# A change to a kernel

A Trainium2 kernel in raw Bass. Each change is traced through the code before it is run; then its result is given, and at the end why.

## The inputs

From the reference program:

~~~python
D_MODEL = 1024
BATCH = 1
SEQ = 512
DEPTH = 2
CTX_LEN = 256
GRID_W = 64
BLOCK = 128
WINDOW = 128
ROPE_BASE = 10000.0
EPS = 1e-6
N_MOD = 6
D_FF = 4 * D_MODEL
A_HEADS = 4
A_HEAD_DIM = D_MODEL // 8
A_WIDTH = A_HEADS * A_HEAD_DIM
A_GATES = 4 * A_HEADS
B_HEADS = 8
B_KV_HEADS = 2
B_HEAD_DIM = D_MODEL // 16
B_WIDTH = B_HEADS * B_HEAD_DIM
B_KV_WIDTH = B_KV_HEADS * B_HEAD_DIM
AB_IN = 4 * A_WIDTH + A_GATES + B_WIDTH + 2 * B_KV_WIDTH
AB_OUT = A_WIDTH + B_WIDTH
C_HEADS = 8
C_KV_HEADS = 2
C_HEAD_DIM = D_MODEL // 8
C_WIDTH = C_HEADS * C_HEAD_DIM
C_KV_WIDTH = C_KV_HEADS * C_HEAD_DIM
C_IN = C_WIDTH + 2 * C_KV_WIDTH
D_MIX = D_MODEL
HEAD_DIM = 64
A_WIDTH_2 = A_HEADS * HEAD_DIM
A_CHUNK = 128
B_DK = 64
B_DV = 64
B_WIDTH_2 = B_HEADS * B_DV
B_CONV = 4
B_CHUNK = 64
C_HEADS_2 = 4
C_DK = 32
C_DV = 64
C_KEY = C_HEADS_2 * C_DK
C_WIDTH_2 = C_HEADS_2 * C_DV
C_RANK = 16
C_TAU = 16.0
C_CHUNK = 64
D_FF_2 = 2816
ALPHA = (2.0 * DEPTH) ** 0.25
EPS_2 = 1e-5
def setup_inputs(seed=0):
    out = dict(first_inputs(seed))
    for name, value in second_inputs(seed + 1).items():
        if name != "x":
            out[name + "_2"] = value
    return out
def setup_inputs(seed=0):
    import zlib
    import numpy as np
    out = dict(_drawn_inputs(seed))
    spreads = {}
    factors = {'norm1_g': 3.129,
     'mlstm_norm_g': 8.0,
     'swa_q_norm_g': 8.0,
     'swa_k_norm_g': 8.0,
     'swa_sink': 8.0,
     'c_q_norm_g': 8.0,
     'c_k_norm_g': 8.0,
     'sgu_ln_g_2': 8.0,
     'sgu_ln_b_2': 57.543,
     'sgu_b_2': 3.502,
     'gdn_norm_g_2': 2.838,
     'gla_gate_b_2': 8.0,
     'gla_norm_g_2': 5.131}
    for name, (base, spread) in spreads.items():
        noise = np.random.default_rng([zlib.crc32(name.encode()), seed]).standard_normal(out[name].shape)
        drawn = base * np.exp(spread * noise) if base else spread * noise
        out[name] = __import__('jax').numpy.asarray(drawn.astype(out[name].dtype))
    for name, factor in factors.items():
        out[name] = (out[name] * factor).astype(out[name].dtype)
    return out
~~~

## The kernel

This version passes the check below. Parts that the changes do not touch are left out, as marked.

~~~python
from contextlib import ExitStack
import numpy as np
import concourse.bass as bass
from concourse import mybir
F32 = mybir.dt.float32
F32R = mybir.dt.float32r
ALU = mybir.AluOpType
ACT = mybir.ActivationFunctionType
AX = mybir.AxisListType.X
P = 128
D = 1024
KD = D // P
# ... lines 13 to 40 left out
FIRST = [("dup0", 128), ("dup1", 128), ("self", 512), ("selb", 512),
         ("cos64", 512), ("sin64", 512), ("cos128", 512), ("sin128", 512)]
SECOND = [("m_ge", 128), ("sel", 1024), ("selp", 512), ("m_gla", 128), ("bd_gla", 256),
          ("rs128", 512), ("rs64", 512)]
def offsets(names):
    at, out = 0, {}
# ... lines 47 to 51 left out
FIRST_AT, N_FIRST = offsets(FIRST)
SECOND_AT, N_SECOND = offsets(SECOND)
def consts():
    r, c = np.arange(P)[:, None], np.arange(P)[None, :]
    a = {}
    a["ident"] = (r == c)
    a["ones"] = np.ones((P, P))
    a["blk64"] = (r // 64 == c // 64)
    a["dup0"], a["dup1"] = (r == c % 64), (r == 64 + c % 64)
# ... lines 61 to 69 stand in the diff
    a["rs128"] = np.broadcast_to(t % 128 != 0, (P, 512))
    a["rs64"] = np.broadcast_to(t % 64 != 0, (P, 512))
    a["cos64"], a["sin64"] = rope_tables(64)
    a["cos128"], a["sin128"] = rope_tables(128)
    a["sin64"], a["sin128"] = np.where(r % 64 < 32, a["sin64"], -a["sin64"]), np.where(r < 64, a["sin128"], -a["sin128"])
    return [np.concatenate([np.asarray(a[n], np.float32) for n, _ in group], 1) for group in (SHARED, FIRST, SECOND)]
def rope_tables(head_dim):
    t = np.arange(SEQ)
    row, col = (t // 64).astype(np.float32), (t % 64).astype(np.float32)
    pairs = head_dim // 4
    inv = (np.float32(10000.0) ** (-np.arange(pairs, dtype=np.float32) / np.float32(pairs))).astype(np.float32)
    ang = np.concatenate([inv[:, None] * row[None], inv[:, None] * col[None]], 0)
    reps = P // ang.shape[0]
    return np.tile(np.cos(ang), (reps, 1)).astype(np.float32), np.tile(np.sin(ang), (reps, 1)).astype(np.float32)
def ftiles(w, cols, kt=KD):
    return [(w, k, c, P) for c in range(cols[0], cols[1], P) for k in range(kt)]
def down_tiles(w, rows):
    return [(w, k, c, P) for c in range(0, D, P) for k in range(rows[0], rows[1])]
# ... lines 88 to 104 left out
def stream():
# ... lines 106 to 117 left out
    for l in range(2):
        for f in ("f", None, "g"):
# ... lines 120 to 124 left out
            else:
                s += mlp_stream([f"{f}1_{l}", f"{f}3_{l}"], f"{f}2_{l}", FF2, PARTS[2], 2)
# ... lines 127 to 130 left out
class Signal:
    def __init__(self, sem):
        self.sem = sem
        self.seen = {}
    def at(self, who, k):
        return self.seen.get(who, 0) + k + 1
    def advance(self, who, n):
        self.seen[who] = self.seen.get(who, 0) + n
    def next(self, who, step=1):
        self.seen[who] = self.seen.get(who, 0) + step
        return self.seen[who]
class Out:
    def __init__(self, bank, ready, who, freed, reuse):
        self.bank, self.ready, self.who, self.freed, self.reuse = bank, ready, who, freed, reuse
class Banks:
# ... lines 146 to 148 left out
    def take(self, who):
        bank = self.first + self.n % (8 - self.first)
        self.n += 1
        self.done[who] += 1
        out = Out(bank, self.n, who, self.done[who], self.user[bank])
        self.user[bank] = (who, self.done[who])
        return out
def program(nc, xT_d, vec_d, shared_d, first_d, second_d, gup_d, sguw_d, sgub_d, crow_d, ada_d, w_d, out_d):
    with ExitStack() as ctx:
        def sb(name, cols):
            return ctx.enter_context(nc.sbuf_tensor(name, [P, cols], F32))
        def signal(name):
            return Signal(ctx.enter_context(nc.semaphore(name)))
        def with_rounded(name, shape):
            at = -(-nc.sbuf_base // 32) * 32
            return (ctx.enter_context(nc.sbuf_tensor(name, shape, F32)),
                    nc.alloc_sbuf_tensor_at(name + "_r", shape, F32R, offset=at))
        XH = ctx.enter_context(nc.sbuf_tensor("XH", [P, 2 * KD, TOK], F32))
        X, H = XH[:, 0:KD, :], XH[:, KD:2 * KD, :]
        H_r = nc.alloc_sbuf_tensor_at("H_r", [P, KD, TOK], F32R, offset=nc.sbuf_base - KD * TOK * 4)
        ring, ring_lo = with_rounded("ring", [P, RING, SLAB, P])
        ring_hi = ctx.enter_context(nc.sbuf_tensor("ring_hi", [P, RING, SLAB, P], F32R))
        ARENA = 24608
# ... lines 172 to 178 stand in the diff
        small = sb("small", 160)
        PS = ctx.enter_context(nc.psum_tensor("PS", [P, 8, 512], F32))
        def V(name, i=0, n=1):
            return vec[:, VOFF[name][0] + i:VOFF[name][0] + i + n]
        def C(name, i=0, n=P):
            if name in SHARED_AT:
                return con[:, SHARED_AT[name] + i:SHARED_AT[name] + i + n]
            at = FIRST_AT[name] if name in FIRST_AT else SECOND_AT[name]
            return con2[:, at + i:at + i + n]
        def area(at, *dims, of=arena):
            n = int(np.prod(dims))
            assert at + n <= ARENA, (at, n)
            a = of[:, at:at + n]
            if len(dims) == 2:
                return a.rearrange("p (a b) -> p a b", a=dims[0])
            if len(dims) == 3:
                return a.rearrange("p (a b c) -> p a b c", a=dims[0], b=dims[1])
            return a
# ... lines 197 to 229 left out
        def v_link(dve, ins):
            ins.then_inc(dve_step.sem, 1)
            dve.wait_ge(dve_step.sem, dve_step.next("dve"))
# ... lines 233 to 259 left out
        def high_up_to(act, slab):
            while Splits.high < min(slab, N_SLABS):
                n = Splits.high
                act.wait_ge(slab_loaded[n % RING].sem, 16 * (n // RING + 1))
                nc.scalar.activation(ring_hi[:, n % RING, :, :], ring[:, n % RING, :, :], ACT.Copy).then_inc(hi_ready.sem, 1)
                Splits.high += 1
        def split_up_to(dve, slab):
            while Splits.at < min(slab, N_SLABS):
# ... lines 268 to 270 left out
                nc.vector.tensor_tensor(ring_lo[:, slot, :, :], ring[:, slot, :, :], ring_hi[:, slot, :, :].bitcast(F32),
                                        ALU.subtract).then_inc(lo_ready.sem, 1)
                Splits.at += 1
        def sq_buf(t, m, lo, hi):
            if t["sums"] == "mean":
                return area(16384 + 512 * m, 512)
            return area(12288 + TOK * m, TOK)[:, lo:hi]
        def first_mean_pe(pe):
            pe.wait_ge(part_sum.sem, part_sum.next("pe"))
            pe.matmul(PS[:, 1, :], C("ones"), scratch[:], start=True, stop=True).then_inc(first_mean.sem, 1)
        def row_sums_pe(pe, t):
            if t["sums"] == "mean":
# ... lines 283 to 285 left out
                pe.matmul(PS[:, 1, :], C("ones"), scratch[:], start=True, stop=False)
# ... lines 287 to 300 left out
            tile_acc.advance("pe", (KD - 2) * n)
            tile_sq.advance("pe", KD * n)
        def squares_act(act, t):
# ... lines 304 to 306 left out
            if t["sums"] == "mean":
# ... lines 308 to 327 left out
        def sums_ahead_dve(dve, t):
# ... lines 329 to 333 left out
            if m == KD - 3:
# ... lines 335 to 337 left out
                nc.vector.tensor_scalar(mean[:], PS[:, 1, :], 2.0 / D, None, ALU.mult).then_inc(first_used.sem, 1)
                dve.wait_ge(first_used.sem, first_used.next("dve"))
                for k in range(m):
                    nc.vector.tensor_tensor(sq_buf(t, k, lo, hi), X[:, k, lo:hi], mean[:], ALU.subtract).then_inc(mean_used.sem, 1)
            if m == KD - 1:
                square_sums(dve, t, [KD - 2])
        def sums_dve(dve, t):
# ... lines 345 to 358 left out
            if m >= KD - 3:
                nc.vector.tensor_tensor(sq_buf(t, m, lo, hi), X[:, m, lo:hi], mean[:], ALU.subtract).then_inc(mean_used.sem, 1)
# ... lines 361 to 422 left out
        def ada_half(dve, n):
# ... lines 424 to 428 left out
            def summed(s, out):
                at = ada_col(l, m, s) + half
                return nc.vector.scalar_tensor_tensor(out=out, in0=w, scalar=1.0, in1=silu_rows[s][:, 512 * half:512 * half + 512],
                                                      op0=ALU.mult, op1=ALU.mult, accum_out=small[:, at:at + 1])
            if l == 0 or m < ADA_FIRST:
                v_link(dve, summed(1, scratch[:]))
# ... lines 435 to 455 left out
        def gemm_evac(eng, who, tiles):
            for i, t in enumerate(tiles + [dict(late=None), dict(late=None)]):
# ... lines 458 to 461 left out
                if who == "act":
                    high_up_to(eng, t["last_slab"] + 3)
                    if "beside_act" in t:
                        t["beside_act"](eng)
                if who == "act" and "sums" in t:
                    squares_act(eng, t)
                if who == "dve":
# ... lines 469 to 473 left out
                    if "beside_dve" in t:
                        t["beside_dve"](eng)
                    if "sums" in t:
                        sums_ahead_dve(eng, t)
                for o, (lo, hi) in zip(t["outs"], t["segs"]):
                    if o.who == who:
                        eng.wait_ge(mm_done.sem, o.ready)
                        width = hi - lo if t["mode"] == "F" else t["n"] * P
                        t["ev"](eng, PS[:, o.bank, 0:width], lo, hi).then_inc(evac[who].sem, 1)
# ... lines 483 to 492 left out
        def ftile(rhs, segs, who, ev, kt=KD, post=None, late=None):
            return dict(mode="F", n=1, kt=kt, segs=segs, rhs=rhs, ev=ev, post=post, late=late, outs=[banks.take(who) for _ in segs],
                        last_slab=planned(kt))
        def ttile(rhs, toks, n, who, ev):
            return dict(mode="T", n=n, kt=KD, segs=[(P * t, P * t + P) for t in toks], rhs=rhs, ev=ev, post=None, late=None,
                        outs=[banks.take(who) for _ in toks], last_slab=planned(KD, n))
        XHI = area(18464, KD, TOK, of=arena_r)
        XHI2 = area(20480, KD, SEQ, of=arena_r)
# ... lines 501 to 513 left out
        def split_input(dve, src, second, k, lo, hi):
# ... lines 515 to 517 left out
            nc.vector.tensor_tensor(H_r[:, k, lo:hi], x, x_hi.bitcast(F32), ALU.subtract).then_inc(xlo_ready.sem, 1)
# ... lines 519 to 528 left out
        def copy_act(dst, scale=1.0):
            def ev(eng, ps, lo, hi):
                return nc.scalar.activation(dst(lo, hi), ps, ACT.Copy, scale=scale)
            return ev
        def copy_square(dst, sq):
            def ev(eng, ps, lo, hi):
                nc.scalar.activation(dst(lo, hi), ps, ACT.Copy)
# ... lines 536 to 538 left out
        def norm_beside(group, mat, scale, gain, rotate, turn):
            def pe_fn(pe):
                for j, (src, sq, o) in enumerate(group):
# ... lines 542 to 545 left out
                    bn_sum.advance("pe", 1)
            def act_fn(act):
# ... lines 548 to 551 left out
                for src, sq, o in group:
                    nc.scalar.activation(sq, sq, ACT.Exp, scale=-0.5).then_inc(bn_std.sem, 1)
# ... lines 554 to 561 left out
        def func_act(dst, func):
            def ev(eng, ps, lo, hi):
                return nc.scalar.activation(dst(lo, hi), ps, func)
            return ev
        def copy_dve(dst):
            def ev(eng, ps, lo, hi):
                return nc.vector.tensor_copy(dst(lo, hi), ps)
            return ev
        def rows_dve_to(pieces, first):
            def ev(eng, ps, lo, hi):
                for dst, at, n in pieces:
                    ins = nc.vector.tensor_copy(dst[0:n, lo - first:hi - first], ps[at:at + n])
                return ins
# ... lines 575 to 584 stand in the diff
        def root(i):
            return mean if i == 1 else rstd
        def norm_act(act, segs, eps, centred, affine):
            inverse_roots(act, segs, eps, centred)
            scaled_act(act, segs, affine)
# ... lines 590 to 596 left out
        def inverse_roots(act, segs, eps, centred):
            def log(i):
                lo, hi = segs[i]
                if centred:
                    return nc.scalar.activation(rstd[:], rstd[:], ACT.Ln, bias=V(eps))
                return nc.scalar.activation(root(i)[:, 0:hi - lo], PS[:, i, 0:hi - lo], ACT.Ln, bias=V(eps), scale=1.0 / D)
            def power(i):
                r = root(i)[:, 0:segs[i][1] - segs[i][0]]
                nc.scalar.activation(r, r, ACT.Exp, scale=-0.5).then_inc(std_ready.sem, 1)
            if centred:
                sum_ready.advance("act", 2)
# ... lines 608 to 645 left out
        def norm_dve(dve, segs, centred, last):
            def centre(k):
                (lo, hi), = segs
                return nc.vector.tensor_tensor(H[:, k, lo:hi], X[:, k, lo:hi], mean[:], ALU.subtract)
            if centred:
                dve.wait_ge(sum_ready.sem, sum_ready.next("dve"))
                v_link(dve, nc.vector.scalar_tensor_tensor(out=scratch[:], in0=PS[:, 1, :], scalar=1.0 / D, in1=ada_extra[:],
                                                           op0=ALU.mult, op1=ALU.subtract))
                v_link(dve, nc.vector.tensor_tensor(scratch[:], scratch[:], scratch[:], ALU.mult))
                dve.wait_ge(sum_ready.sem, sum_ready.next("dve"))
                nc.vector.scalar_tensor_tensor(out=rstd[:], in0=PS[:, 0, :], scalar=1.0 / D, in1=scratch[:],
                                               op0=ALU.mult, op1=ALU.subtract).then_inc(var_ready.sem, 1)
                v_link(dve, nc.vector.scalar_tensor_tensor(out=mean[:], in0=PS[:, 1, :], scalar=1.0 / D, in1=ada_extra[:],
# ... lines 659 to 662 left out
            else:
                sum_ready.advance("dve", len(segs))
# ... lines 665 to 700 left out
        def ada_act(act):
# ... lines 702 to 710 left out
            for i in range(N_ADA):
                act.wait_ge(ada_out.sem, i + 1)
                nc.scalar.activation(ada_rows[0:2, 512 * i:512 * i + 512], PS[0:2, 2 + i, :], ACT.Copy).then_inc(ada_row.sem, 1)
        def later_loads(act):
# ... lines 715 to 717 left out
            act.dma_start(con2[:, 0:FIRST_AT["cos128"]], first_d[:, 0:FIRST_AT["cos128"]]).then_inc(first_loaded.sem, 16)
# ... lines 719 to 760 left out
        def head_norm(items, at):
# ... lines 762 to 766 left out
            def act_fn(act):
                for g in range(0, len(items), per):
# ... lines 769 to 780 left out
                    for i in group:
                        r = rs[i % HRS][:, 0:width(items[i])]
                        nc.scalar.activation(r, r, ACT.Exp, scale=-0.5).then_inc(hn_std.sem, 1)
# ... lines 784 to 807 left out
        def attention(groups, scale, p_at, pt_at, by_diagonal):
# ... lines 809 to 897 left out
            def act_fn(act):
                for i in range(n + 4):
# ... lines 900 to 908 left out
                    if 2 <= i < n + 2:
# ... lines 910 to 917 left out
                        nc.scalar.activation(turned[gi % 2][:, 0:kt, j * P:j * P + P], src, ACT.Copy).then_inc(at_tc.sem, 1)
# ... lines 919 to 989 left out
        def split_hidden(h_hi, h, h_lo):
            def post(dve, o, lo, hi):
                dve.wait_ge(evac[o.who].sem, o.freed)
                v_link(dve, high_part(h_hi(lo, hi), h(lo, hi)))
                nc.vector.tensor_tensor(h_lo(lo, hi), h(lo, hi), h_hi(lo, hi).bitcast(F32), ALU.subtract).then_inc(hidden_ready.sem, 1)
# ... lines 995 to 1061 left out
        def gates_sum_dve(dve):
# ... lines 1063 to 1066 left out
            nc.vector.tensor_tensor(g_, g_, F_, ALU.subtract).then_inc(gate_rows.sem, 1)
# ... lines 1068 to 1101 left out
        def mlstm_pe(pe):
# ... lines 1103 to 1109 left out
            def spread(i):
                h, (lo, hi) = PASSES[i]
                if i >= 1:
                    pe.wait_ge(ml_e.sem, PASS_END[i - 1] + 1)
                for d, sel in enumerate(("self", "selb")):
                    ins = pe.matmul(PS[:, d, 0:hi - lo], C(sel, P * h)[0:64], G_[:, lo:hi], start=True, stop=True)
                ins.then_inc(ml_g.sem, 1)
# ... lines 1117 to 1120 left out
            for n, (i, s) in enumerate(STEPS):
# ... lines 1122 to 1129 left out
                for d in range(2):
                    a, b, _ = reach(d, s, lo, hi)
# ... lines 1132 to 1161 left out
        def mlstm_dve(dve):
# ... lines 1163 to 1191 left out
            for n, (i, s) in enumerate(STEPS):
# ... lines 1193 to 1197 left out
                for d in range(2):
                    a, b, _ = reach(d, s, lo, hi)
# ... lines 1200 to 1207 left out
        def mlstm_out_act(act):
            rs = small[:, 136:160]
            a_link(act, nc.scalar.activation(rs, rs, ACT.Ln, bias=V("eps1"), scale=1.0 / P))
            nc.scalar.activation(rs, rs, ACT.Exp, scale=-0.5).then_inc(mo_std.sem, 1)
# ... lines 1212 to 1228 left out
        def mlstm_out_dve(dve):
# ... lines 1230 to 1235 left out
            for h in range(4):
                rows = qa[:, h, :].rearrange("p (t c) -> p t c", c=P)
                nc.vector.tensor_tensor(rows, rows, row_sq[:, h, :].unsqueeze(2).to_broadcast([P, NT, P]), ALU.mult).then_inc(mo_ht.sem, 1)
# ... lines 1239 to 1241 left out
        def b_groups():
            out = []
            for blk in range(NT):
# ... lines 1245 to 1250 left out
                for kv in range(2):
                    heads = [4 * kv + j for j in range(4)]
                    half = [64 * (h % 2) for h in heads]
# ... lines 1254 to 1274 left out
        def c_plan():
# ... lines 1276 to 1286 left out
            for at, g in ((4, k_group(0)), (5, k_group(1)), (6, q_group(0)), (7, q_group(2)), (8, q_group(4))):
                t[at]["beside_pe"], t[at + 1]["beside_act"], t[at + 1]["beside_dve"] = g
            last_pe, t[10]["beside_act"], t[10]["beside_dve"] = q_group(6)
            t[10]["beside_pe_at"] = {3: last_pe}
            first_turn = t[5]["beside_dve"]
# ... lines 1292 to 1294 left out
            t[5]["beside_dve"] = first_dve
            return together(t, 4)
        def to_lat(dst):
            return lambda lo, hi: dst[:, lo - CTX:hi - CTX]
        def c_groups():
            out = []
            for blk in range(NLT):
                for kv in range(2):
                    def put(ps, kv=kv, blk=blk):
                        return nc.scalar.activation(H[:, 4 * kv:4 * kv + 4, CTX + blk * P:CTX + blk * P + P], ps, ACT.Copy)
# ... lines 1305 to 1309 left out
        qkv = area(2048, 12, 512)
        zp = area(8192, 4, 512)
        de, be = area(10240, 512), area(10752, 512)
# ... lines 1313 to 1320 left out
        def ffn_plans(l):
            n = FF2 // P // PARTS[2]
            h_hi, h, h_lo = area(0, n, SEQ, of=arena_r), area(n * SEQ, n, SEQ), area(n * SEQ, n, SEQ, of=arena_r)
            out = []
            banks.first = 2
            for q in range(PARTS[2]):
# ... lines 1327 to 1341 left out
                out += (together(up, 4) if q == 0 else up) + down_tiles(with_sums(down, "mean") if q == PARTS[2] - 1 else down, 1, n)
# ... lines 1343 to 1346 left out
        def conv_dve(l, i):
            t = CONV_ORDER[i]
            y, x = area(SC + 2048 + 512 * (i % 4), 512), qkv[:, t, :]
# ... lines 1350 to 1359 left out
        def conv_first_tap(l, i):
            t = CONV_ORDER[i]
            def ev(act, ps, lo, hi):
                nc.scalar.activation(qkv[:, t, :], ps, ACT.Copy)
                if i >= 4:
                    act.wait_ge(cv_done.sem, 12 * l + i - 3)
                return nc.scalar.activation(area(SC + 2048 + 512 * (i % 4), 512), ps, ACT.Copy, scale=V("conv", 48 * l + 36 + t))
            return ev
        def conv_act(i):
            def late(act):
                act.wait_ge(cv.sem, cv.next("act"))
                nc.scalar.activation(qkv[:, CONV_ORDER[i], :], area(SC + 2048 + 512 * (i % 4), 512), ACT.Silu).then_inc(cv_done.sem, 1)
# ... lines 1372 to 1374 left out
        def l2_squares_act(act, l, part):
# ... lines 1376 to 1378 left out
            for i in range(4):
                nc.scalar.activation(sq_l2[i], qkv[:, CONV_ORDER[4 * part + i], :], ACT.Square).then_inc(l2_sq.sem, 1)
# ... lines 1381 to 1386 left out
        def l2_roots_act(act):
# ... lines 1388 to 1391 left out
            for i in range(4):
                nc.scalar.activation(sq_l2[i], sq_l2[i], ACT.Exp, scale=-0.5).then_inc(l2_std.sem, 1)
        def l2_scale_dve(dve, part):
            for i in range(4):
                x = qkv[:, CONV_ORDER[4 * part + i], :]
                dve.wait_ge(l2_std.sem, l2_std.next("dve"))
                ins = nc.vector.scalar_tensor_tensor(out=x, in0=x, scalar=0.125 if part else 1.0, in1=sq_l2[i], op0=ALU.mult, op1=ALU.mult)
            ins.then_inc(l2_done.sem, 1)
        def in_plan(l):
            banks.first = 4
            t = [ftile(x_x, LAT, "dve", rows_dve_to([(be, 0, 8), (de, 32, 8), (gl, 64, 16)], CTX))]
# ... lines 1403 to 1409 left out
            gates = t[0]["outs"][0]
            t[7]["beside_act"] = lambda act: l2_squares_act(act, l, 0)
            t[7]["beside_pe"] = lambda pe: l2_sums_pe(pe, l, 0)
            t[8]["beside_act"] = lambda act: (gate_logs_act(act, l, gates), l2_roots_act(act))
            t[9]["beside_dve"] = lambda dve: (l2_scale_dve(dve, 0), gate_sums_dve(dve, l))
# ... lines 1415 to 1425 stand in the diff
        R4 = area(18944, 512)
        R4T = area(19456, 4, P)
        kbeta = area(19968, 4, 512)
        (gr_exp, gr_rows, gr_r4, gr_t, gr_tc, gr_k, gr_v, gr_kc) = (signal(n) for n in (
            "gdn_gate_exps", "gdn_row_args", "gdn_rows", "gdn_rows_turned", "gdn_rows_token_major", "gdn_keys_turned", "gdn_values_turned",
            "gdn_key_rows_weighted"))
        row0, row1 = rstd[0:8, :], mean[0:8, :]
        def gate_logs_act(act, l, gates):
            r = de[0:8]
            act.wait_ge(evac["dve"].sem, gates.freed)
            a_link(act, nc.scalar.activation(r, r, ACT.Identity, bias=V("dt_b", l)[0:8]))
            a_link(act, nc.scalar.activation(row0, r, ACT.Abs))
            nc.scalar.activation(small[0:8, 56:57], V("a_log", l)[0:8], ACT.Exp)
            a_link(act, nc.scalar.activation(row0, row0, ACT.Exp, scale=-1.0))
            nc.scalar.activation(row0, row0, ACT.Ln, bias=V("one")[0:8]).then_inc(gr_exp.sem, 1)
        def gate_sums_dve(dve, l):
            r = de[0:8]
            dve.wait_ge(small_loaded.sem, 64 + 48 * l)
            v_link(dve, nc.vector.memset(R4, 0.0))
            dve.wait_ge(gr_exp.sem, gr_exp.next("dve"))
            v_link(dve, nc.vector.scalar_tensor_tensor(out=row0, in0=r, scalar=0.0, in1=row0, op0=ALU.max, op1=ALU.add))
            v_link(dve, nc.vector.tensor_scalar(row0, row0, small[0:8, 56:57], -1.0, ALU.mult, ALU.mult))
            v_link(dve, nc.vector.tensor_tensor_scan(r, C("rs128", 0, 512)[0:8], row0, 0.0, ALU.mult, ALU.add))
            r3 = r.rearrange("p (c t) -> p c t", t=P)
            nc.vector.tensor_tensor(row1.rearrange("p (c t) -> p c t", t=P), r3[:, :, P - 1:P].to_broadcast([8, 4, P]), r3,
                                    ALU.subtract).then_inc(gr_rows.sem, 1)
        def gate_rows_act(act):
            act.wait_ge(gr_rows.sem, gr_rows.next("act"))
# ... lines 1454 to 1462 stand in the diff
        def turned_rows_act(act):
            act.wait_ge(gr_t.sem, gr_t.next("act"))
            nc.scalar.activation(R4T, PS[:, 0, :].rearrange("p (a b) -> p a b", a=4), ACT.Copy).then_inc(gr_tc.sem, 1)
        def turn(pe, n, first):
            for p in range(4):
                ins = pe.transpose(PS[:, n, P * p:P * p + P], qkv[:, first + p, P * n:P * n + P], C("ident"))
# ... lines 1469 to 1483 left out
        def key_rows_dve(dve, l):
            dve.wait_ge(l2_done.sem, 2 * l + 2)
            dve.wait_ge(gr_tc.sem, gr_tc.next("dve"))
            for n in range(4):
                dve.wait_ge(gr_k.sem, gr_k.next("dve"))
                nc.vector.tensor_tensor(heads_of(ktok[:, n, :]), heads_of(PS[:, n, :]), row_weights(n, 64), ALU.mult).then_inc(gr_kc.sem, 1)
# ... lines 1490 to 1493 left out
        def mix_plan():
# ... lines 1495 to 1500 left out
            tiles = with_sums([ftile(x_x, LAT, "dve", ev_for(m)) for m in range(KD)], "mean")
# ... lines 1502 to 1505 left out
        wsT = con2[:, N_SECOND:N_SECOND + 4 * P].rearrange("p (a b) -> p a b", a=4)
        bs_row = scratch
# ... lines 1508 to 1523 left out
        def units_pe(pe, l):
# ... lines 1525 to 1550 left out
            for h in range(4):
                o = 64 * (h % 2)
                for n in range(NLT):
                    dst = PS[o:o + 64, h // 2, P * n:P * n + P]
                    pe.matmul(dst, vt(n, slice(64 * h, 64 * h + 64)), wsT[:, h, :], start=True, stop=False)
                    ins = pe.matmul(dst, C("ones")[0:1, 0:64], bs_row[0:1, P * h:P * h + P], start=False, stop=True)
# ... lines 1557 to 1575 left out
        def units_act(act, l):
# ... lines 1577 to 1579 left out
            a_link(act, nc.scalar.activation(e1, e1, ACT.Exp, scale=-1.0))
# ... lines 1581 to 1586 left out
            a_link(act, nc.scalar.activation(rstd[:], PS[:, 1, :], ACT.Ln, bias=V("eps2"), scale=1.0 / 256))
            nc.scalar.activation(rstd[:], rstd[:], ACT.Exp, scale=-0.5).then_inc(sg_std.sem, 1)
            act.wait_ge(ga_cum.sem, ga_cum.next("act"))
            nc.scalar.activation(e1, bc, ACT.Exp)
            nc.scalar.activation(gtg, bc.rearrange("p (c t) -> p c t", t=64)[:, :, 63], ACT.Exp)
            nc.scalar.activation(e2, bc, ACT.Exp, scale=-1.0)
            nc.scalar.activation(kdec, kdec, ACT.Exp).then_inc(ga_exp.sem, 1)
            act.wait_ge(sg_t.sem, sg_t.next("act"))
            nc.scalar.activation(Y[:, 6, :], PS[:, 2, :], ACT.Copy)
            nc.scalar.activation(Y[:, 7, :], PS[:, 3, :], ACT.Copy).then_inc(sg_tc.sem, 1)
            act.wait_ge(ga_kt.sem, ga_kt.next("act"))
            nc.scalar.activation(kdt, PS[:, 5, :].rearrange("p (a b) -> p a b", a=4), ACT.Copy).then_inc(ga_ktc.sem, 1)
        def centre_v_dve(dve):
            dve.wait_ge(sg_z.sem, sg_z.next("dve"))
            v_link(dve, nc.vector.tensor_scalar(mean[:], PS[:, 0, :], 1.0 / 256, None, ALU.mult))
            for t in range(2):
                ins = nc.vector.tensor_tensor(vp_[:, t, :], vp_[:, t, :], mean[:], ALU.subtract)
# ... lines 1604 to 1607 left out
        def norm_v_dve(dve, l):
            dve.wait_ge(sg_mean.sem, sg_mean.next("dve"))
            dve.wait_ge(sg_std.sem, sg_std.next("dve"))
            for t in range(2):
                v_link(dve, nc.vector.tensor_tensor(vp_[:, t, :], vp_[:, t, :], rstd[:], ALU.mult))
# ... lines 1613 to 1618 left out
        def gla_decay_dve(dve):
            dve.wait_ge(ga_log.sem, ga_log.next("dve"))
            v_link(dve, nc.vector.scalar_tensor_tensor(out=bc, in0=bc, scalar=0.0, in1=e1, op0=ALU.min, op1=ALU.subtract))
# ... lines 1622 to 1624 left out
            nc.vector.tensor_tensor(kdec.rearrange("p (c t) -> p c t", t=64), b3[:, :, 63:64].to_broadcast([P, 8, 64]), b3,
                                    ALU.subtract).then_inc(ga_cum.sem, 1)
# ... lines 1627 to 1655 left out
        class Block4:
            def __init__(self, view):
                self.all = view
            def chunk(self, n):
                return self.all[:, n // 2, P * (n % 2):P * (n % 2) + P]
        def pair(view512):
            return Block4(view512.rearrange("p (a b) -> p a b", a=2))
        def pt_of(h):
            return pair(area(22016 + 512 * h, 512)) if h < 4 else pair(H[:, h - 2, CTX:TOK])
        def lt_of(h):
            return XH[:, 2 * h:2 * h + 2, 0:CTX]
        def lt(h, n, rows, cols):
            return XH[rows, 2 * h + n // 2, P * (n % 2) + cols.start:P * (n % 2) + cols.stop]
        def lt_blocks(q):
            return XH[quad(q), :, 0:CTX].rearrange("p k (a t) -> p t k a", a=2)[:, 32 * q:32 * q + 32, :, :]
        def lt_cols(rows, heads, cols):
            return XH[rows, 2 * heads.start:2 * heads.stop, 0:CTX].rearrange("p k (a t) -> p k a t", a=2)[:, :, :, cols]
        def half(h):
            return slice(64 * (h % 2), 64 * (h % 2) + 64)
# ... lines 1675 to 1677 left out
        X64 = area(4096, 32, 64)
        LD, XD = area(18944, 32, 32), silu_ctx[:].rearrange("p (a b) -> p a b", a=32)
        Y32, Y64 = area(6144, 32, 32), area(7168, 16, 64)
        outer = area(24064, 256)
        (so_beta, so_kb, so_kk, so_in, so_arg, so_exp, so_L, so_x, so_y, so_yc, so_off, so_offa, so_offv, so_z, so_zc, so_top, so_topc) = (signal(n) for n in (
# ... lines 1683 to 1709 stand in the diff
            for g in range(2):
                for m in range(16):
                    h, n, i = 4 * g + m // 4, m % 4, 16 * g + m
                    pe.matmul(PS[quad(1), g, 32 * m:32 * m + 32], lt(h, n, quad(0), quad(1)), X64[quad(0), i, 0:32], start=True, stop=True)
                    ins = pe.matmul(PS[quad(3), 2 + g, 32 * m:32 * m + 32], lt(h, n, quad(2), quad(3)), X64[quad(2), i, 0:32],
# ... lines 1715 to 1741 left out
        def form_act(act):
            for h in range(8):
                act.wait_ge(so_arg.sem, so_arg.next("act"))
                nc.scalar.activation(pt_of(h).all, pt_of(h).all, ACT.Exp).then_inc(so_exp.sem, 1)
        def solve_act(act):
            for g in range(2):
                act.wait_ge(so_y.sem, so_y.next("act"))
                for q in (1, 3):
                    nc.scalar.activation(Y32[quad(q), 16 * g:16 * g + 16, :], PS[quad(q), q - 1 + g, :].rearrange("p (m c) -> p m c", m=16),
                                         ACT.Copy).then_inc(so_yc.sem, 1)
            for g in range(2):
                act.wait_ge(so_off.sem, so_off.next("act"))
                nc.scalar.activation(X64[quad(1), 16 * g:16 * g + 16, 0:32], PS[quad(1), 4 + g, :].rearrange("p (m c) -> p m c", m=16),
                                     ACT.Copy, scale=-1.0).then_inc(so_offa.sem, 1)
            for r in range(4):
                act.wait_ge(so_z.sem, so_z.next("act"))
                if r >= 2:
                    act.wait_ge(so_top.sem, so_top.at("act", r - 2))
                nc.scalar.activation(Y64[TOP, 8 * (r % 2):8 * (r % 2) + 8, :], PS[TOP, r, :].rearrange("p (m c) -> p m c", m=8),
                                     ACT.Copy).then_inc(so_zc.sem, 1)
            so_top.advance("act", 4)
# ... lines 1763 to 1771 stand in the diff
                    for n in range(4):
# ... lines 1773 to 1785 stand in the diff
                o = outer[:, 0:below * cols].rearrange("p (i c) -> p i c", i=below)
                v_link(dve, nc.vector.tensor_tensor(o, LD[:, j + 1:32, j].unsqueeze(2).to_broadcast([P, below, cols]),
                                                    XD[:, j, 0:cols].unsqueeze(1).to_broadcast([P, below, cols]), ALU.mult))
                v_link(dve, nc.vector.tensor_tensor(XD[:, j + 1:32, 0:cols], XD[:, j + 1:32, 0:cols], o, ALU.subtract))
        def solve_dve(dve, l):
# ... lines 1791 to 1819 left out
                                            PS[quad(q), 4 + q + g, :].rearrange("p (k a c) -> p k a c", k=8, a=2), -1.0, None,
                                            ALU.mult).then_inc(so_offv.sem, 1)
            for r in range(4):
                dve.wait_ge(so_top.sem, so_top.next("dve"))
                nc.vector.tensor_scalar(lt_cols(LOW, slice(2 * r, 2 * r + 2), TOP), PS[LOW, 4 + r, :].rearrange("p (k a c) -> p k a c", k=4, a=2),
                                        -1.0, None, ALU.mult).then_inc(so_topc.sem, 1)
# ... lines 1826 to 1836 stand in the diff
                ins = pe.matmul(PS[:, 0, 4 * p:4 * p + 4], C("selp", P * p)[0:8], de[0:8, P - 1::P], start=True, stop=True)
            ins.then_inc(re_gt.sem, 1)
# ... lines 1839 to 1849 stand in the diff
                if n >= 1:
                    pe.wait_ge(re_sn.sem, re_sn.next("pe"))
                    for p in range(4):
                        ins = pe.matmul(PS[:, 0, P * p:P * p + P], kbeta[:, p, cols], S[:, p, :], start=True, stop=True)
                    ins.then_inc(re_w.sem, 1)
                    for p in range(4):
                        ins = pe.matmul(PS[:, 4 + p, cols], S[:, p, :], qkv[:, p, cols], start=True, stop=False, skip_group_check=True)
                    pe.wait_ge(re_r.sem, re_r.next("pe"))
                    for h in range(8):
                        ins = pe.matmul(PS[:, 2, 64 * h:64 * h + 64], lt(h, n, FULL, FULL), rr[:, 64 * h:64 * h + 64], start=True, stop=True)
                    ins.then_inc(re_t.sem, 1)
                pe.wait_ge(re_u.sem, re_u.next("pe"))
                if n < 3:
                    for p in range(4):
                        ins = pe.matmul(PS[:, 3, P * p:P * p + P], ktok[:, n, P * p:P * p + P], uu[:, P * p:P * p + P], start=True, stop=True)
                    ins.then_inc(re_s.sem, 1)
                for h in range(8):
                    ins = pe.matmul(PS[half(h), 4 + h // 2, cols], uu[:, 64 * h:64 * h + 64], pt_of(h).chunk(n), start=(n == 0), stop=True,
                                    skip_group_check=True)
                ins.then_inc(re_o.sem, 1)
                if n == 0:
# ... lines 1871 to 1877 stand in the diff
                act.wait_ge(re_t.sem, re_t.next("act"))
                if n >= 1:
                    act.wait_ge(re_o.sem, re_o.at("act", n - 1))
                nc.scalar.activation(uu, PS[:, 3 if n == 0 else 2, :], ACT.Copy).then_inc(re_u.sem, 1)
            re_o.advance("act", 4)
        def rec_dve(dve):
            for p in range(4):
                dve.wait_ge(re_eg.sem, re_eg.next("dve"))
                nc.vector.tensor_tensor(qkv[:, p, :], qkv[:, p, :], PS[:, 1 + p % 2, :], ALU.mult)
                nc.vector.tensor_tensor(kbeta[:, p, :], kbeta[:, p, :], PS[:, 1 + p % 2, :], ALU.mult).then_inc(re_qd.sem, 1)
            dve.wait_ge(re_gtx.sem, re_gtx.next("dve"))
            for n in range(4):
                if n >= 1:
                    dve.wait_ge(re_w.sem, re_w.next("dve"))
                    nc.vector.tensor_tensor(rr, vtok[:, n, :], PS[:, 0, :], ALU.subtract).then_inc(re_r.sem, 1)
                if n < 3:
                    dve.wait_ge(re_s.sem, re_s.next("dve"))
                    blocks_of = C("blk64").unsqueeze(1).to_broadcast([P, 4, P])
                    update = PS[:, 3, :].rearrange("p (a b) -> p a b", a=4)
                    if n == 0:
                        nc.vector.tensor_tensor(S, update, blocks_of, ALU.mult).then_inc(re_sn.sem, 1)
                    else:
                        nc.vector.tensor_tensor(S, S, gtot[:, :, n:n + 1].to_broadcast([P, 4, P]), ALU.mult)
                        v_link(dve, nc.vector.tensor_tensor(tS, update, blocks_of, ALU.mult))
                        nc.vector.tensor_tensor(S, S, tS, ALU.add).then_inc(re_sn.sem, 1)
            dve.wait_ge(re_o.sem, re_o.next("dve", 4))
# ... lines 1904 to 1908 left out
        def rope_act(act):
            act.dma_start(con2[:, FIRST_AT["cos128"]:N_FIRST], first_d[:, FIRST_AT["cos128"]:N_FIRST]).then_inc(rope_loaded.sem, 16)
        def second_loads(l):
            def fn(act):
                if l == 0:
                    act.dma_start(con2[:, 0:N_SECOND], second_d).then_inc(small_loaded.sem, 16)
# ... lines 1915 to 1924 left out
        def add_gemm(tiles, before=None):
# ... lines 1926 to 1946 left out
        add_gemm(ab_plan(), before=silu_rows_act)
# ... lines 1948 to 1955 left out
        add_gemm(c_plan(), before=rope_act)
# ... lines 1957 to 1977 left out
        def _(pe):
            for pe_part, _, _, barrier in stages:
# ... lines 1980 to 1984 left out
        def _(act):
            for _, act_part, _, barrier in stages:
# ... lines 1987 to 1991 left out
        def _(dve):
            for _, _, dve_part, barrier in stages:
# ... lines 1994 to 1998 left out
        def _(pool):
            ada_fetch(pool)
        @block.sync
        def _(sp):
# ... lines 2003 to 2013 left out
            sp.wait_ge(stage.sem, 3 * sum(barrier for _, _, _, barrier in stages))
            sp.wait_ge(stored.sem, 16 * KD)
def kernel(**inputs):
    import concourse.bacc as bacc
    from concourse.bass_utils import run_bass_kernel_spmd as run
    a = {k: np.ascontiguousarray(v) for k, v in inputs.items()}
    def columns(v):
        return v.reshape(-1, P).T
    def rows(v, at):
# ... lines 2023 to 2040 left out
    def spread(w, pieces):
        out = np.zeros((w.shape[0], P), w.dtype)
        for c, n, at in pieces:
            out[:, at:at + n] = w[:, c:c + n]
        return out
# ... lines 2046 to 2064 left out
    ins, args = {}, []
    for name, arr in arrays.items():
        arr = np.ascontiguousarray(arr)
        ins[name + "_dram"] = arr
        args.append(nc.dram_tensor(name + "_dram", arr.shape, F32, kind="ExternalInput").ap())
# ... lines 2070 to 2073 left out
~~~

## The check

Each version is built for the chip and then run in the instruction-level simulator with its race detector on. The run must end, and the outputs must be finite and agree with the reference within bounds. A version can fail by a data race, a semaphore race, a deadlock, NaN or inf, wrong values, a read of memory that it has not written, or a refusal by the build. The simulator fills memory that was never written with NaN and refuses most reads of bytes that still belong to an earlier tile.

## Change 1, to the kernel above

~~~diff
--- before.py
+++ after.py
@@ -61,9 +61,10 @@
     a["neg_ge"] = np.where(c >= r, 0.0, NEG)
     a["neg_le"] = np.where(c <= r, 0.0, NEG)
     a["m_ge"] = (c >= r)
-    for name, base, heads in (("self", 0, 4), ("selb", 32, 4), ("sel", 0, 8)):
+    for name, base, heads in (("self", 0, 4), ("selb", 32, 4)):
         a[name] = np.concatenate([np.broadcast_to(r == base + h, (P, P)) for h in range(heads)], 1)
-    a["selp"] = np.concatenate([(r == 2 * p + c // 64) for p in range(4)], 1)
+    a["sel"] = np.concatenate([np.broadcast_to((r == h) | (r == 32 + h), (P, P)) for h in range(8)], 1)
+    a["selp"] = np.concatenate([(r == 2 * p + c // 64) | (r == 32 + 2 * p + c // 64) for p in range(4)], 1)
     a["m_gla"] = (c >= r) & (c // 64 == r // 64)
     a["bd_gla"] = (r // 32 == np.arange(256)[None, :] // 64)
     t = np.arange(512)[None, :]
@@ -172,7 +173,7 @@
         arena, arena_r = with_rounded("arena", [P, ARENA])
         vec = sb("vec", NVEC)
         con = sb("con", N_SHARED)
-        con2 = sb("con2", max(N_FIRST, N_SECOND + 4 * P))
+        con2, con2_r = with_rounded("con2", [P, max(N_FIRST, N_SECOND + 4 * P)])
         mods = ctx.enter_context(nc.sbuf_tensor("mods", [P, 2, 2, 48], F32))
         amul = ctx.enter_context(nc.sbuf_tensor("amul", [P, 2, 2, 2, 8], F32))
         cs = ctx.enter_context(nc.sbuf_tensor("cs", [P, 8, 2], F32))
@@ -575,10 +576,10 @@
             return ev
         def streams(lo, hi):
             return [(s, max(lo, a), min(hi, b)) for s, a, b in ((1, 0, CTX), (0, CTX, TOK)) if max(lo, a) < min(hi, b)]
-        scratch = sb("scratch", 512)
+        scratch, scratch_r = with_rounded("scratch", [P, 512])
         diags = scratch
         rstd = sb("rstd", 512)
-        mean = sb("mean", 512)
+        mean, mean_r = with_rounded("mean", [P, 512])
         ada_extra = sb("ada_extra", 512)
         silu_ctx = sb("silu_ctx", D)
         silu_rows = (con2[:, FIRST_AT["cos128"]:FIRST_AT["cos128"] + D], silu_ctx[:])
@@ -1415,11 +1416,11 @@
             t[11]["beside_act"] = lambda act: l2_squares_act(act, l, 1)
             t[11]["beside_pe"] = lambda pe: l2_sums_pe(pe, l, 1)
             t[12]["beside_act"] = lambda act: (l2_roots_act(act), gate_rows_act(act))
-            t[13]["beside_dve"] = lambda dve: l2_scale_dve(dve, 1)
+            t[13]["beside_dve"] = lambda dve: (l2_scale_dve(dve, 1), zero_rows_dve(dve, l))
             t[13]["beside_pe"] = lambda pe: turn_rows_pe(pe, l)
-            t[14]["beside_act"] = turned_rows_act
+            t[14]["beside_act"] = lambda act: (turned_rows_act(act), high_rows_act(act))
             t[15]["beside_pe"] = lambda pe: turn_keys_pe(pe, l)
-            t[16]["beside_dve"] = lambda dve: key_rows_dve(dve, l)
+            t[16]["beside_dve"] = lambda dve: (key_rows_dve(dve, l), low_rows_dve(dve))
             t[18]["beside_pe"] = lambda pe: turn_values_pe(pe, l)
             t[19]["beside_dve"] = value_rows_dve
             return together(t, 4)
@@ -1454,9 +1455,29 @@
             nc.scalar.activation(R4[64:72, :], row1, ACT.Exp)
             nc.scalar.activation(R4[32:40, :], de[0:8], ACT.Copy)
             nc.scalar.activation(R4[0:8, :], be[0:8, :], ACT.Sigmoid).then_inc(gr_r4.sem, 1)
+            nc.scalar.activation(row0, de[0:8], ACT.Exp).then_inc(gr_r4.sem, 1)
+        gr_zero, gr_hi = signal("gdn_split_rows_zeroed"), signal("gdn_rows_high")
+        be_r = area(10752, 512, of=arena_r)
+        row_splits = [(de[0:8], be_r), (R4[0:8], mean_r), (row0, scratch_r)]
+        def zero_rows_dve(dve, l):
+            dve.wait_ge(gr_r4.sem, 2 * l + 2)
+            for _, t_r in row_splits:
+                ins = nc.vector.memset(t_r[0:40].bitcast(F32), 0.0)
+            ins.then_inc(gr_zero.sem, 1)
+        def high_rows_act(act):
+            act.wait_ge(gr_zero.sem, gr_zero.next("act"))
+            for x, t_r in row_splits:
+                ins = nc.scalar.activation(t_r[0:8], x, ACT.Copy)
+            ins.then_inc(gr_hi.sem, 1)
+        def low_rows_dve(dve):
+            dve.wait_ge(gr_hi.sem, gr_hi.next("dve"))
+            for x, t_r in row_splits:
+                nc.vector.tensor_tensor(t_r[32:40], x, t_r[0:8].bitcast(F32), ALU.subtract)
+        def spread(pe, dst, name, at, rows):
+            return pe.matmul(dst, con2_r[0:40, SECOND_AT[name] + at:SECOND_AT[name] + at + P], rows[0:40, :], start=True, stop=True)
         def turn_rows_pe(pe, l):
             pe.wait_ge(l2_std.sem, 8 * l + 8)
-            pe.wait_ge(gr_r4.sem, l + 1)
+            pe.wait_ge(gr_r4.sem, 2 * l + 1)
             for n in range(4):
                 ins = pe.transpose(PS[:, 0, P * n:P * n + P], R4[:, P * n:P * n + P], C("ident"))
             ins.then_inc(gr_t.sem, 1)
@@ -1683,27 +1704,41 @@
             "solve_beta_spread", "solve_beta_keys", "solve_key_products", "solve_inputs", "solve_decay_args", "solve_decays", "solve_L",
             "solve_inverses32", "solve_y32", "solve_y32_copied", "solve_off32", "solve_off32_by_act", "solve_off32_by_dve", "solve_y64",
             "solve_y64_copied", "solve_off64", "solve_off64_copied"))
+        so_lt, so_kq = signal("solve_L_weighted"), signal("solve_query_products")
         def form_pe(pe):
-            for p in range(4):
-                if p >= 1:
-                    pe.wait_ge(so_kb.sem, so_kb.at("pe", p - 1))
-                pe.matmul(PS[:, 0, :], C("selp", P * p)[0:8], R4[0:8, :], start=True, stop=True).then_inc(so_beta.sem, 1)
+            def beta(p):
+                if p >= 2:
+                    pe.wait_ge(so_kb.sem, so_kb.at("pe", p - 2))
+                spread(pe, PS[:, 4 * (p % 2), :], "selp", P * p, mean_r).then_inc(so_beta.sem, 1)
+            def decays(p):
                 for s in range(2):
                     if p >= 1:
-                        pe.wait_ge(so_L.sem, so_L.at("pe", 2 * p - 2 + s))
-                    pe.matmul(PS[:, 1 + 4 * s, :], C("sel", P * (2 * p + s))[0:8], de[0:8, :], start=True, stop=True)
+                        pe.wait_ge(so_arg.sem, so_arg.at("pe", 2 * p - 2 + s))
+                    ins = spread(pe, PS[:, 1 + 4 * s, :], "sel", P * (2 * p + s), be_r)
+                ins.then_inc(so_in.sem, 1)
+            def products(p, bank, of):
                 for n in range(4):
                     for s in range(2):
-                        ins = pe.matmul(PS[:, 3 + 4 * s, P * n:P * n + P], qkv[half(s), 4 + p, P * n:P * n + P],
-                                        qkv[half(s), p, P * n:P * n + P], start=True, stop=True)
-                ins.then_inc(so_in.sem, 1)
+                        ins = pe.matmul(PS[:, bank + 4 * s, P * n:P * n + P], qkv[half(s), 4 + p, P * n:P * n + P],
+                                        of[half(s), p, P * n:P * n + P], start=True, stop=True)
+                return ins
+            beta(0)
+            decays(0)
+            for p in range(4):
+                if p < 3:
+                    beta(p + 1)
                 pe.wait_ge(so_kb.sem, so_kb.at("pe", p))
-                for n in range(4):
-                    for s in range(2):
-                        ins = pe.matmul(PS[:, 2 + 4 * s, P * n:P * n + P], qkv[half(s), 4 + p, P * n:P * n + P],
-                                        kbeta[half(s), p, P * n:P * n + P], start=True, stop=True)
-                ins.then_inc(so_kk.sem, 1)
+                if p >= 1:
+                    pe.wait_ge(so_lt.sem, so_lt.at("pe", 2 * p - 1))
+                products(p, 2, kbeta).then_inc(so_kk.sem, 1)
+                if p < 3:
+                    decays(p + 1)
+                if p >= 1:
+                    pe.wait_ge(so_L.sem, so_L.at("pe", 2 * p - 1))
+                products(p, 3, qkv).then_inc(so_kq.sem, 1)
             so_kb.advance("pe", 4)
+            so_arg.advance("pe", 8)
+            so_lt.advance("pe", 8)
             so_L.advance("pe", 8)
         def solve_pe(pe):
             pe.wait_ge(so_x.sem, so_x.next("pe"))
@@ -1763,9 +1798,9 @@
         def form_dve(dve):
             v_link(dve, nc.vector.memset(XD, 0.0))
             nc.vector.memset(silu_ctx[:, 0:1024:33], 1.0)
-            for p in range(4):
+            def args(p):
                 dve.wait_ge(so_beta.sem, so_beta.next("dve"))
-                nc.vector.tensor_tensor(kbeta[:, p, :], qkv[:, 4 + p, :], PS[:, 0, :], ALU.mult).then_inc(so_kb.sem, 1)
+                nc.vector.tensor_tensor(kbeta[:, p, :], qkv[:, 4 + p, :], PS[:, 4 * (p % 2), :], ALU.mult).then_inc(so_kb.sem, 1)
                 dve.wait_ge(so_in.sem, so_in.next("dve"))
                 for s in range(2):
                     h = 2 * p + s
@@ -1773,13 +1808,22 @@
                         ins = nc.vector.scalar_tensor_tensor(out=pt_of(h).chunk(n), in0=PS[:, 1 + 4 * s, P * n:P * n + P],
                                                              scalar=R4T[:, n, 32 + h:33 + h], in1=C("neg_ge"), op0=ALU.subtract, op1=ALU.add)
                     ins.then_inc(so_arg.sem, 1)
-                dve.wait_ge(so_kk.sem, so_kk.at("dve", p))
+            def weighted(p):
+                dve.wait_ge(so_kk.sem, so_kk.next("dve"))
                 for s in range(2):
-                    A, products = pt_of(2 * p + s).all, [PS[:, i + 4 * s, :].rearrange("p (a b) -> p a b", a=2) for i in (2, 3)]
                     dve.wait_ge(so_exp.sem, so_exp.next("dve"))
-                    v_link(dve, nc.vector.tensor_tensor(lt_of(2 * p + s), A, products[0], ALU.mult))
-                    nc.vector.tensor_tensor(A, A, products[1], ALU.mult).then_inc(so_L.sem, 1)
-            so_kk.advance("dve", 4)
+                    nc.vector.tensor_tensor(lt_of(2 * p + s), pt_of(2 * p + s).all, PS[:, 2 + 4 * s, :].rearrange("p (a b) -> p a b", a=2),
+                                            ALU.mult).then_inc(so_lt.sem, 1)
+                dve.wait_ge(so_kq.sem, so_kq.next("dve"))
+                for s in range(2):
+                    A = pt_of(2 * p + s).all
+                    dve.wait_ge(so_lt.sem, so_lt.next("dve"))
+                    nc.vector.tensor_tensor(A, A, PS[:, 3 + 4 * s, :].rearrange("p (a b) -> p a b", a=2), ALU.mult).then_inc(so_L.sem, 1)
+            args(0)
+            for p in range(4):
+                if p < 3:
+                    args(p + 1)
+                weighted(p)
         def rows_dve_of_inverse(dve, first, last):
             for j in range(first, last):
                 below, cols = 31 - j, j + 1
@@ -1826,11 +1870,10 @@
         S = area(11264, 4, P)
         uu = area(11776, 512)
         tS = area(13824, 4, P)
-        egx = area(14336, 512)
         gtot = small[:, 64:80].rearrange("p (q n) -> p q n", q=4)
         rr = area(13312, 512)
-        (re_eg0, re_eg, re_qd, re_gt, re_gtx, re_w, re_r, re_t, re_u, re_s, re_sn, re_o) = (signal(n) for n in (
-            "rec_exp_rows", "rec_exp_spread", "rec_qk_decayed", "rec_total_spread", "rec_total_exp", "rec_k_product", "rec_rest", "rec_solved",
+        (re_eg, re_qd, re_gt, re_gtx, re_w, re_r, re_t, re_u, re_s, re_sn, re_o) = (signal(n) for n in (
+            "rec_exp_spread", "rec_qk_decayed", "rec_total_spread", "rec_total_exp", "rec_k_product", "rec_rest", "rec_solved",
             "rec_u", "rec_update", "rec_state", "rec_outputs"))
         def rec_pe(pe):
             for p in range(4):
@@ -1839,11 +1882,10 @@
             for h in range(8):
                 ins = pe.matmul(PS[:, 3, 64 * h:64 * h + 64], lt(h, 0, FULL, FULL), vtok[:, 0, 64 * h:64 * h + 64], start=True, stop=True)
             ins.then_inc(re_t.sem, 1)
-            pe.wait_ge(re_eg0.sem, re_eg0.next("pe"))
             for p in range(4):
                 if p >= 2:
                     pe.wait_ge(re_qd.sem, re_qd.next("pe"))
-                pe.matmul(PS[:, 1 + p % 2, :], C("selp", P * p)[0:8], egx[0:8, :], start=True, stop=True).then_inc(re_eg.sem, 1)
+                spread(pe, PS[:, 1 + p % 2, :], "selp", P * p, scratch_r).then_inc(re_eg.sem, 1)
             pe.wait_ge(re_gtx.sem, re_gtx.at("pe", 0))
             for n in range(4):
                 cols = slice(P * n, P * n + P)
@@ -1871,7 +1913,6 @@
                     pe.wait_ge(re_qd.sem, re_qd.next("pe", 2))
             re_gtx.advance("pe", 1)
         def rec_act(act):
-            nc.scalar.activation(egx[0:8, :], de[0:8, :], ACT.Exp).then_inc(re_eg0.sem, 1)
             act.wait_ge(re_gt.sem, re_gt.next("act"))
             nc.scalar.activation(gtot, PS[:, 0, 0:16].rearrange("p (q n) -> p q n", q=4), ACT.Exp).then_inc(re_gtx.sem, 1)
             for n in range(4):
~~~

### Trace

**Step 1. Inventory.**
- Consts: `sel` and `selp` gain a second set of ones at rows 32 onward. `self` and `selb` are unchanged.
- `con2`, `scratch` and `mean` get F32R aliases over the same bytes.
- `in_plan`: tile 13 adds `zero_rows_dve`, tile 14 adds `high_rows_act`, tile 16 adds `low_rows_dve`.
- `gate_rows_act` adds `row0 = Exp(de)`, so `gr_r4` now rises by 2 per layer. New signals are `gr_zero` and `gr_hi`. Split rows go in `be_r`, `mean_r` and `scratch_r`.
- `form_pe` and `form_dve` are reordered over banks 0 to 7, with new signals `so_lt` and `so_kq`.
- `rec_*`: `egx` and `re_eg0` are removed, and the spread reads `scratch_r`.

**Step 2. Selectors.** `spread` contracts rows 0 to 39. For `selp`, p=1, column 64 has ones at rows 3 and 35. With high parts in rows 0:8 and low parts in rows 32:40, the product is high plus low of head 3. Rows 8:32 are zero in the selector and zeroed in the moving operand. K=40 starts at partition 0, and the 512 columns fill one bank. For `sel`, h=7 uses rows 7 and 39. The sums are right.

**Step 3. Aliases.** `with_rounded` rounds `sbuf_base` up to 32 and places the alias there, as it already does for `ring` and `arena`. `con2_r` reads bytes that a DMA wrote through `con2`. They are 0 and 1 in the selectors, so rounding loses nothing. Whether the builder objects to that name is not shown in the printed lines.

**Step 4. gr_r4.** Layer 0: the Sigmoid gives 1 and the new Exp gives 2. `turn_rows_pe` waits for 1 and `zero_rows_dve` for 2. Layer 1: they wait for 3 and 4. Both incrementing instructions are on ScalarE, a strict FIFO. By value 2l+2, `row1` (mean), `be` and `de` have been read by the earlier activations, so zeroing `mean[0:40]` and `be[0:40]` does not overtake them. The new Exp writes `row0` after `gr_rows`, which comes after the scan that read it.

**Step 5. The splits.** The last memset increments `gr_zero`, ScalarE waits, writes three high parts and increments `gr_hi`, and VectorE waits and writes rows 32:40. Each subtract has two SBUF inputs that both start at partition 0, so the quadrant hazard in the Trainium skill's VectorE page is absent. The output at partition 32 is 8 rows. The low rows carry no increment; the form stage is a later stage whose barrier is not printed. Tiles 13, 14 and 16 create no circular wait: zero, high and low come in that order.

**Step 6. form, first trips.** PE issues beta(0) to bank 0 and decays(0) to banks 1 and 5. At p=0 it issues beta(1) to bank 4, waits for kb 1, writes kk to banks 2 and 6, then decays(1) after arg 1 and arg 2, and kq to banks 3 and 7. VectorE runs args(0), args(1), then weighted(0). args(1) needs beta 2 and in 2, and neither needs weighted(0). No cycle appears.

**Step 7. form, middle and last.** p=1: beta(2) waits for kb 1, which frees bank 0. kk waits for `so_lt` 2, which frees banks 2 and 6, and kq waits for `so_L` 2, which frees banks 3 and 7. p=3: there is no further beta or decays; kk waits for lt 6 and L 6, both from weighted(2). The advances of 4, 8, 8 and 8 match the totals. In `weighted`, each in-place multiply of A waits for its own `so_lt`, covering the earlier read of A. The exps are consumed 8 in 8.

**Step 8. rec.** The removed `re_eg0` wait goes with the removed Exp; both ends are gone. `scratch_r` was completed in an earlier stage. ScalarE now starts with `re_gt`, which PE raises first.

**Step 9. Who else owns scratch?** `bs_row = scratch`, and `units_pe` reads `bs_row[0:1, P * h:P * h + P]` as the bias matmul's moving row. When is it loaded? `second_loads` is partly left out, but the counts speak. `gate_sums_dve`, beside tile 9 of `in_plan`, waits for `small_loaded` 64 + 48*l. Layer 0 is con2 (16) plus three loads (48), and layer 1 adds three more. The per-layer small inputs in the signature are `gup_d`, `sguw_d` and `sgub_d`, exactly three. So the bias row appears to be in `scratch[0:1]` before tile 9.

**Step 10. Following it.** Four tiles later `zero_rows_dve` runs `nc.vector.memset(t_r[0:40].bitcast(F32), 0.0)` over `scratch_r`, and `high_rows_act` fills row 0 with exp(de) of head 0. No printed line reloads the bias. `units_pe` adds that row, multiplied by ones, to the spatial mix with `start=False`. The bias `sgu_b_2` is replaced by finite decay exponentials. No wait is missing on this chain, since `small_loaded` precedes the memset on VectorE, so this is not a race.

**Step 11. Stage order.** Could another order of stages save it? The destroyed row is lost during `in_plan`. The units need products of `in_plan`: form and rec overwrite its input (`pt_of` takes H[2..5], and `kbeta` overlaps XHI2), so they read after it in either order. If they run before form, `centre_v_dve` also writes all of `mean[:]` over the beta splits, and `spread(..., mean_r)` then reads wrong betas. If they run after rec, the bias is lost. The stage list itself is left out. Only a bias load issued after tile 14, uncounted in 64 + 48*l, would spare the bias.

**Step 12. Weighing.** Waits, banks and operands of the rewritten form stage hold. The fault that remains is lifetime: `scratch`, and possibly `mean`, have a second owner in `units_*`. The bytes are written and finite, so neither a NaN nor an unwritten read is expected. The forecast is wrong values, with uncertainty from the unprinted loads and stage list.

Verdict before the run: it gives wrong values (chance of passing: 27 in 100).

### Result

The version read memory that it had not written, or went out of bounds.

~~~text
RuntimeError: Attempt to read data for sbuf tensor con2_r_52 (id: 16) accessed memory that's potentially conflicting with
  - con2 (line 165, 
~~~

## Why change 1 failed

Another version passed the same check. Against the failing version (the hunks that bear on the fault; 3 others are left out):

~~~diff
--- before.py
+++ after.py
@@ -1455,26 +1455,31 @@
             nc.scalar.activation(R4[64:72, :], row1, ACT.Exp)
             nc.scalar.activation(R4[32:40, :], de[0:8], ACT.Copy)
             nc.scalar.activation(R4[0:8, :], be[0:8, :], ACT.Sigmoid).then_inc(gr_r4.sem, 1)
-            nc.scalar.activation(row0, de[0:8], ACT.Exp).then_inc(gr_r4.sem, 1)
+            nc.scalar.activation(exp_row, de[0:8], ACT.Exp).then_inc(gr_r4.sem, 1)
         gr_zero, gr_hi = signal("gdn_split_rows_zeroed"), signal("gdn_rows_high")
         be_r = area(10752, 512, of=arena_r)
-        row_splits = [(de[0:8], be_r), (R4[0:8], mean_r), (row0, scratch_r)]
+        SEL, SELP = SECOND_AT["sel"], SECOND_AT["selp"]
+        exp_row, exp_r = rstd[64:72, :], area(13312, 512, of=arena_r)
+        row_splits = [(de[0:8], be_r, 0), (R4[0:8], mean_r, 0), (exp_row, exp_r, 64)]
         def zero_rows_dve(dve, l):
+            if l == 0:
+                nc.vector.tensor_copy(con2_r[:, SEL:SEL + 1536], con2[:, SEL:SEL + 1536])
             dve.wait_ge(gr_r4.sem, 2 * l + 2)
-            for _, t_r in row_splits:
-                ins = nc.vector.memset(t_r[0:40].bitcast(F32), 0.0)
+            for _, t_r, at in row_splits:
+                ins = nc.vector.memset(t_r[at:at + 40].bitcast(F32), 0.0)
             ins.then_inc(gr_zero.sem, 1)
         def high_rows_act(act):
             act.wait_ge(gr_zero.sem, gr_zero.next("act"))
-            for x, t_r in row_splits:
-                ins = nc.scalar.activation(t_r[0:8], x, ACT.Copy)
+            for x, t_r, at in row_splits:
+                ins = nc.scalar.activation(t_r[at:at + 8], x, ACT.Copy)
             ins.then_inc(gr_hi.sem, 1)
         def low_rows_dve(dve):
             dve.wait_ge(gr_hi.sem, gr_hi.next("dve"))
-            for x, t_r in row_splits:
-                nc.vector.tensor_tensor(t_r[32:40], x, t_r[0:8].bitcast(F32), ALU.subtract)
-        def spread(pe, dst, name, at, rows):
-            return pe.matmul(dst, con2_r[0:40, SECOND_AT[name] + at:SECOND_AT[name] + at + P], rows[0:40, :], start=True, stop=True)
+            for x, t_r, at in row_splits:
+                nc.vector.tensor_tensor(t_r[at + 32:at + 40], x, t_r[at:at + 8].bitcast(F32), ALU.subtract)
+        def spread(pe, dst, name, at, rows, base=0):
+            at += SECOND_AT[name]
+            return pe.matmul(dst, con2_r[base:base + 40, at:at + P], rows[base:base + 40, :], start=True, stop=True)
         def turn_rows_pe(pe, l):
             pe.wait_ge(l2_std.sem, 8 * l + 8)
             pe.wait_ge(gr_r4.sem, 2 * l + 1)
@@ -1871,13 +1876,13 @@
         uu = area(11776, 512)
         tS = area(13824, 4, P)
         gtot = small[:, 64:80].rearrange("p (q n) -> p q n", q=4)
-        rr = area(13312, 512)
+        rr = area(14336, 512)
         (re_eg, re_qd, re_gt, re_gtx, re_w, re_r, re_t, re_u, re_s, re_sn, re_o) = (signal(n) for n in (
             "rec_exp_spread", "rec_qk_decayed", "rec_total_spread", "rec_total_exp", "rec_k_product", "rec_rest", "rec_solved",
             "rec_u", "rec_update", "rec_state", "rec_outputs"))
         def rec_pe(pe):
             for p in range(4):
-                ins = pe.matmul(PS[:, 0, 4 * p:4 * p + 4], C("selp", P * p)[0:8], de[0:8, P - 1::P], start=True, stop=True)
+                ins = pe.matmul(PS[:, 0, 4 * p:4 * p + 4], con2_r[0:8, SELP + P * p:SELP + P * p + P].bitcast(F32), de[0:8, P - 1::P], start=True, stop=True)
             ins.then_inc(re_gt.sem, 1)
             for h in range(8):
                 ins = pe.matmul(PS[:, 3, 64 * h:64 * h + 64], lt(h, 0, FULL, FULL), vtok[:, 0, 64 * h:64 * h + 64], start=True, stop=True)
~~~

`spread` makes TensorE read `con2_r[0:40, ...]`. No printed line writes anything under `con2_r`. The selector bytes arrive only through `con2`, by `act.dma_start(con2[:, 0:N_SECOND], second_d)`. The message reports that a read through `con2_r` met memory "potentially conflicting with" `con2`. The check refuses a read of bytes that still belong to another, earlier name, and these still belonged to `con2`. The first such read is likely `beta(0)` in `form_pe`, the first printed call of `spread`.

In the passing kernel, `H_r` is written through its own name in `split_input` and `ring_lo` in `split_up_to` before they serve. `be_r`, `mean_r` and `scratch_r` are also written under their own names.

The repair adds `nc.vector.tensor_copy(con2_r[:, SEL:SEL + 1536], con2[:, SEL:SEL + 1536])`, 1024 + 512 columns, once at `l == 0`. The remaining `selp` read in `rec_pe` moves to `con2_r[...].bitcast(F32)`, matching the new owner of the bytes.

The copy writes 0 and 1 onto the same addresses, both exact when rounded. It therefore satisfies the checker's ownership rule and changes no value. `gate_sums_dve` had already waited on `small_loaded` in an earlier tile. On a chip the matmul would read the same bits, so by the code only the checker objects to this read. Not run.

The trace in hindsight. Step 3 failed. It noted that `con2_r` "reads bytes that a DMA wrote through `con2`", then closed on "rounding loses nothing" and left the name to the builder. It likened the alias to `ring` and `arena` without asking who writes each alias. A search for `con2_r` in the change finds the definition and one read, with no write, and the check as stated refuses bytes still belonging to an earlier tile. That settled the case before the run. Step 12 carried the error on: it said that the operands of the rewritten form stage hold and that no unwritten read was expected, but `con2_r` is an operand of that stage and was never written under its name. Step 7 has a slip that does not bear on the result: at p=3 kk waits for `so_lt` 6, and the wait for `so_L` 6 comes before kq.

Steps 9 and 10 raised a second fault: the memset of `scratch_r[0:40]` over `bs_row = scratch`. The run stopped at the refused read, so it does not show whether this memset would give wrong values. The passing version does not have it: `row_splits` now uses `exp_r`, an arena area, instead of `scratch_r`.

Step 11's conditional is sound: units run before form would overwrite the beta splits in `mean`. The passing version keeps `mean_r` in `row_splits`, which suggests that the units do not run in that place, though the stage list is not printed.

To carry over. When a change adds a second name at the same SBUF address, find for each read through the new name a write under that name; a DMA through the old name does not count for this checker, even when the bits would be right.
